# One transformer layer: MoBA and NSA attention plus mixture-of-experts feed-forward

A Trainium2 kernel in raw Bass, and a series of changes to it. Each change is traced through the code, then its result is given.

The kernel normalises 256 tokens, projects them by jobs that the tensor engine runs from weight chunks in `ring`, and walks 24 attention slots in a software pipeline. In each slot the tensor engine makes scores in PSUM, the vector engine adds a distance table and takes the minimum, the scalar engine exponentiates, and the tensor engine transposes and multiplies by the values. A routed feed-forward follows: for each expert a one-hot matrix gathers up to 64 tokens, the up and down weights stream through the twelve units of `ring`, and a weighted matrix adds the result back in PSUM. Every engine has its own instruction stream in one block, and counted semaphores such as `job_done`, `job_read`, `z_done` and `p_scaled` order the streams.

## The inputs

The reference program's inputs, by name, type and shape:

~~~text
x: float32 [1, 256, 1024]
attn_norm_g: float32 [1, 1024]
w_in: float32 [1, 1024, 2840]
cmp_pe_k: float32 [1, 32, 64]
cmp_pe_v: float32 [1, 32, 64]
cmp_w1_k: float32 [1, 2048, 64]
cmp_w2_k: float32 [1, 64, 64]
cmp_w1_v: float32 [1, 2048, 64]
cmp_w2_v: float32 [1, 64, 64]
w_out: float32 [1, 1024, 1024]
ffn_norm_g: float32 [1, 1024]
w_router: float32 [1, 1024, 32]
b_router: float32 [1, 32]
w_up: float32 [1, 32, 1024, 2048]
b_up: float32 [1, 32, 2048]
w_down: float32 [1, 32, 1024, 1024]
b_down: float32 [1, 32, 1024]
final_norm_g: float32 [1024]
~~~

## The kernel

This version passes the check below. Parts that the changes do not touch are left out, as marked.

~~~python
from contextlib import ExitStack
import concourse.bass as bass
from concourse import mybir
P = 128
ALU = mybir.AluOpType
ACT = mybir.ActivationFunctionType
AX = mybir.AxisListType
F32 = mybir.dt.float32
I32 = mybir.dt.int32
U32 = mybir.dt.uint32
ds = bass.ds
CAP = 64
BIG = 1e33
EPS = 1e-5
def hybrid_layer(nc, x, attn_norm_g, w_in, cmp_pe_k, cmp_pe_v, cmp_w1_k, cmp_w2_k, cmp_w1_v, cmp_w2_v, w_out,
                 ffn_norm_g, w_router, b_router, w_up, b_up, w_down, b_down, final_norm_g, out):
    _, S, D = x.shape
    E = w_router.shape[2]
    F = w_down.shape[2]
    HD = 64
    H = 8
    G = 2
    HG = H // G
    NT = S // P
    KD = D // P
    NC = (S - 32) // 16 + 1
    CMP_L = 32
    LP = CMP_L // 2
    TOPK = 4
    IN = w_in.shape[2]
    assert NT == 2 and KD == 8 and D == 1024 and F == 1024 and E == 32 and IN == 2840
    moba_slope = [2.0 ** (-8.0 * (2 * h + 1) / 16) for h in range(H)]
    nsa_slope = [2.0 ** (-8.0 * (2 * h + 2) / 16) for h in range(H)]
    nsa_order = [g * HG + j for j in range(HG) for g in range(G)]
    MORE = -(-S // CAP) - 1
    NOV = S * TOPK // (CAP + 1)
    CHUNK = 512
    chunk_width = [min(CHUNK, IN - c * CHUNK) for c in range(-(-IN // CHUNK))]
    UNITS = 12
    UNIT = 2048
    UP_UNITS = 8
    DOWN_UNITS = 4
    slots = [("moba", h) for h in range(H)] + [("slc", h) for h in nsa_order] + [("win", h) for h in nsa_order]
    NSLOT = len(slots)
    T_LAG, PV_LAG = 2, 3
    ZB = 4
    pre_jobs = ["mq0", "mk0"]
    slot_jobs = ["mv0", "mv1", "mq1", "mk1", "nq0", "kwvw", "vw1", "ksvs", "kcvc", "nq1"]
    jobs = pre_jobs + slot_jobs
    job_at = {n: i for i, n in enumerate(jobs)}
    last_job_of_chunk = {0: "mq1", 1: "mk1", 2: "mv1", 3: "nq1", 4: "kcvc", 5: "vw1"}
    CM1_SLOT, CM2_SLOT, CS_SLOT, CT_SLOT = 11, 13, 15, 19
    ctx = ExitStack()
    with ctx:
        def sb(name, shape, dt=F32):
            return ctx.enter_context(nc.sbuf_tensor(name, shape, dt))
        def sem(name):
            return ctx.enter_context(nc.semaphore(name))
        ps = ctx.enter_context(nc.psum_tensor("ps", [P, 8, 512], F32))
        ring = sb("ring", [P, UNITS, UNIT])
        wout = sb("wout", [P, KD, D])
        xt = sb("xt", [P, NT, D])
        xs = sb("xs", [P, NT, D])
        xT = sb("xT", [P, KD, S])
        ident = sb("ident", [P, P])
        upper = sb("upper", [P, P])
        ones = sb("ones", [P, P])
        prm = sb("prm", [48, P])
        prmT = sb("prmT", [P, 48])
        w2k = sb("w2k", [HD, HD])
        w2v = sb("w2v", [HD, HD])
        wr = sb("wr", [P, KD, E])
        br = sb("br", [P, E])
        sq_sum = sb("sq_sum", [P, 6])
        ms = sb("ms", [P, 6])
        root = sb("root", [P, 6])
        rstd = sb("rstd", [P, 6])
# ... lines 78 to 82 left out
        WORK = 13280
        work = sb("work", [P, WORK])
        at = [0]
        def carve(n, *dims):
            a = work[:, at[0]:at[0] + n]
            at[0] += n
            assert at[0] <= WORK
            if len(dims) == 2:
                return a.rearrange("p (a b) -> p a b", a=dims[0])
            if len(dims) == 3:
                return a.rearrange("p (a b c) -> p a b c", a=dims[0], b=dims[1])
            return a
# ... lines 95 to 111 left out
        R = [carve(2 * LP * 15, 2, LP, 15) for _ in range(2)]
# ... lines 113 to 128 left out
        iota_e = carve(32)
        iota_t = carve(128)
        lg = carve(64, 2, 32)
        top = carve(16, 2, 8)
# ... lines 133 to 141 left out
        M = carve(64, 2, 32)
        posp = carve(66, 2, 33)
        Wt = carve(66, 2, 33)
        WT = carve(256)
# ... lines 146 to 154 left out
        t2 = carve(512, 2, 256)
        t3 = carve(512, 2, 256)
        av = carve(512, 2, 256)
        aT = carve(512, 4, 128)
        yv = carve(512)
# ... lines 160 to 173 left out
        PJ = [0, 1]
        SB = [2, 3]
        TB = [4, 5]
        OB = [6, 7]
        XG, XTB = 0, 1
        UP = ps[:, 2:4, :]
        OUT = [[4, 5], [6, 7]]
# ... lines 181 to 189 left out
        ident_ready = sem("ident_ready")
        const_ready = sem("const_ready")
        pool_chain = sem("pool_chain")
        dist_ready = sem("dist_ready")
        tab_ready = sem("tab_ready")
        ctab_ready = sem("ctab_ready")
        iotas_ready = sem("iotas_ready")
        gfin_ready = sem("gfin_ready")
        prmT_ps = sem("prmT_ps")
# ... lines 199 to 254 left out
        up_used = sem("up_used")
        swi = sem("swi")
        sig_done = sem("sig_done")
        a_ready = sem("a_ready")
# ... lines 259 to 273 left out
        def win_unit(c, k):
            w = chunk_width[c]
            return ring[:, 2 * c + k // 4, (k % 4) * w:(k % 4) * w + w]
        def cmp_tokens(src, parity):
            return bass.AP(tensor=src.tensor, offset=src.offset + parity, ap=[list(src.ap[0]), [2, LP], [16, NC]])
        def head_of(slot):
            kind, h = slots[slot]
            if kind == "moba":
                b = (h % 2) * HD
                return (mqT[b:b + HD, h // 2, :], mkT[b:b + HD, h // 2, :],
                        lambda t: mv[:, t, h * HD:(h + 1) * HD], h * HD)
            g, j = h // HG, h % HG
            b = g * HD
            kT, v = (ksT, vs) if kind == "slc" else (kwT, vw)
            return nqT[b:b + HD, j, :], kT[b:b + HD, :], lambda t: v[:, t, b:b + HD], h * HD
        def score_jobs(slot):
            kind, h = slots[slot]
            if kind == "moba":
                need = ["mq0", "mk0"] if h < 4 else ["mq1", "mk1"]
            else:
                need = ["nq0" if h % HG < 2 else "nq1", "ksvs" if kind == "slc" else "kwvw"]
            return max(job_at[n] for n in need) + 1
        def value_jobs(slot):
            return job_at[{"moba": "mv1", "slc": "ksvs", "win": "vw1"}[slots[slot][0]]] + 1
        block = ctx.enter_context(nc.Block())
        @block.sync
        def _(sp):
            for n in range(NT):
                sp.dma_start(xt[:, n, :], x_v[n]).then_inc(x_in[n], 16)
            for c in (0, 1, 2, 3, 5, 4):
                w = chunk_width[c]
                for half in range(2):
                    sp.dma_start(ring[:, 2 * c + half, 0:4 * w].rearrange("p (k n) -> p k n", k=4),
                                 win_v[:, 4 * half:4 * half + 4, c * CHUNK:c * CHUNK + w])\
                      .then_inc(unit_in[2 * c + half], 16)
            def load_wout(n):
                sp.dma_start(wout[:, 2 * n:2 * n + 2, :], wout_v[:, 2 * n:2 * n + 2, :]).then_inc(wout_in[n], 16)
            def load_unit(e, u):
                if u < UP_UNITS:
                    sp.dma_start(ring[:, u, :], up_v[ds(e, 1), u].rearrange("a p f -> p (a f)"))\
                      .then_inc(unit_in[u], 16)
                else:
                    sp.dma_start(ring[:, u, :].rearrange("p (j d) -> p j d", j=2),
                                 down_v[ds(e, 1), u - UP_UNITS].rearrange("a p j d -> p (a j) d"))\
                      .then_inc(unit_in[u], 16)
            for n in range(1, 4):
                load_wout(n)
            for u in range(UNITS):
                if u == 6:
                    sp.wait_ge(cm1_done, 1)
                    load_wout(0)
                sp.wait_ge(job_done, job_at[last_job_of_chunk[u // 2]] + 1)
                load_unit(0, u)
            def load_expert(i, e):
                for u in range(UP_UNITS):
                    sp.wait_ge(up_used, UP_UNITS * (i - 1) + u + 1)
                    load_unit(e, u)
                for u in range(DOWN_UNITS):
                    sp.wait_ge(down_used, DOWN_UNITS * (i - 1) + u + 1)
                    load_unit(e, UP_UNITS + u)
            with sp.Fori(1, E) as i:
                load_expert(i, i)
            sp.wait_ge(ovi_ready, 1)
            more = sp.value_load(ovi[0:1, 2 * NOV:2 * NOV + 1], min_val=0, max_val=NOV)
            with sp.If(more > 0):
                with sp.Fori(0, more) as o:
                    e = sp.value_load(ovi[0:1, ds(o, 1)], min_val=0, max_val=E - 1)
                    load_expert(o + E, e)
            for n in range(NT):
                sp.wait_ge(fin_ready, n + 1)
                sp.dma_start(out_v[n], xs[:, n, :]).then_inc(out_sent, 16)
            sp.wait_ge(out_sent, 16 * NT)
        @block.gpsimd
        def _(pool):
            chain = [0]
            def link(ins):
                chain[0] += 1
                ins.then_inc(pool_chain, 1)
                pool.wait_ge(pool_chain, chain[0])
            link(pool.memset(ident[:], 0.0))
            pool.affine_select(out=ident[:], in_=ident[:], compare_op=ALU.not_equal, fill=1.0, base=0,
                               pattern=[[-1, P]], channel_multiplier=1).then_inc(ident_ready, 1)
            link(pool.iota(dist, pattern=[[-1, 2 * P]], base=P, channel_multiplier=1,
                           allow_small_or_imprecise_dtypes=True))
            pool.affine_select(out=dist, in_=dist, compare_op=ALU.is_ge, fill=BIG, base=P,
                               pattern=[[-1, 2 * P]], channel_multiplier=1).then_inc(dist_ready, 1)
            pool.wait_ge(dist_ready, 1)
            for h in range(H):
                pool.tensor_scalar(tabs[:, h, :], dist, moba_slope[h], None, ALU.mult).then_inc(tab_ready, 1)
            pool.memset(ones[:], 1.0).then_inc(const_ready, 1)
            pool.memset(upper[:], 1.0).then_inc(const_ready, 1)
            pool.memset(cz, 0.0).then_inc(const_ready, 1)
            pool.memset(hTv[0:HD], 0.0).then_inc(const_ready, 1)
            pool.memset(vc, 0.0).then_inc(const_ready, 1)
            pool.wait_ge(const_ready, 5)
            pool.affine_select(out=upper[:], in_=upper[:], compare_op=ALU.is_gt, fill=0.0, base=0,
                               pattern=[[1, P]], channel_multiplier=-1).then_inc(const_ready, 1)
            link(pool.iota(cdist, pattern=[[P, NT], [-16, 16]], base=-(CMP_L - 1), channel_multiplier=1,
                           allow_small_or_imprecise_dtypes=True))
            link(pool.tensor_scalar(cmask, cdist, 0.0, None, ALU.is_ge))
            link(pool.affine_select(out=cdist, in_=cdist, compare_op=ALU.is_ge, fill=BIG, base=-(CMP_L - 1),
                                    pattern=[[P, NT], [-16, 16]], channel_multiplier=1))
            for h in range(H):
                pool.tensor_scalar(ctab[:, :, h, :], cdist, nsa_slope[h], None, ALU.mult).then_inc(ctab_ready, 1)
            for n, h in enumerate(nsa_order):
                pool.wait_ge(z_done, n + 1)
                pool.tensor_scalar(tabs[:, n, :], dist, nsa_slope[h], None, ALU.mult).then_inc(tab_ready, 1)
            pool.wait_ge(proj_done, NT)
            pool.iota(iota_e, pattern=[[1, E]], base=0, channel_multiplier=0,
                      allow_small_or_imprecise_dtypes=True).then_inc(iotas_ready, 1)
            pool.iota(iota_t, pattern=[[0, 2], [1, CHUNK // 8]], base=1, channel_multiplier=0,
                      allow_small_or_imprecise_dtypes=True).then_inc(iotas_ready, 1)
            pool.iota(iota_o, pattern=[[1, NOV]], base=0, channel_multiplier=0,
                      allow_small_or_imprecise_dtypes=True).then_inc(iotas_ready, 1)
            pool.iota(more_k, pattern=[[CAP, MORE]], base=CAP, channel_multiplier=0,
                      allow_small_or_imprecise_dtypes=True).then_inc(iotas_ready, 1)
            pool.iota(ecol, pattern=[[0, 1]], base=0, channel_multiplier=1,
                      allow_small_or_imprecise_dtypes=True).then_inc(iotas_ready, 1)
            pool.memset(posp, 0.0).then_inc(iotas_ready, 1)
            pool.memset(Wt, 0.0).then_inc(iotas_ready, 1)
            pool.wait_ge(late_in, 32)
            pool.partition_broadcast(gfin, gfin[0:1, :], P).then_inc(gfin_ready, 1)
            if CAP < 64:
                pool.wait_ge(iotas_ready, 7)
                pool.memset(iota_t[:, CAP:64], -7.0).then_inc(iotas_ready, 1)
                pool.memset(iota_t[:, 64 + CAP:128], -7.0).then_inc(iotas_ready, 1)
        IOTAS = 7 if CAP == 64 else 9
        @block.scalar
        def _(act):
            act.dma_start(prm[0:8, :], attn_norm_g.rearrange("o (k p) -> (o k) p", p=P)).then_inc(prm_in, 16)
            act.dma_start(prm[8:16, :], ffn_norm_g.rearrange("o (k p) -> (o k) p", p=P)).then_inc(prm_in, 16)
            act.dma_start(prm[16:32, :], cmp_pe_k.rearrange("o (l t) d -> (o l) (t d)", t=2)).then_inc(prm_in, 16)
            act.dma_start(prm[32:48, :], cmp_pe_v.rearrange("o (l t) d -> (o l) (t d)", t=2)).then_inc(prm_in, 16)
            act.dma_start(w1k, cmp_w1_k.rearrange("o (c p) j -> p (o c) j", p=P)).then_inc(cmpw_in, 16)
            act.dma_start(w1v, cmp_w1_v.rearrange("o (c p) j -> p (o c) j", p=P)).then_inc(cmpw_in, 16)
            act.dma_start(w2k[:], cmp_w2_k[0]).then_inc(cmpw_in, 16)
            act.dma_start(w2v[:], cmp_w2_v[0]).then_inc(cmpw_in, 16)
            act.dma_start(wr[:], w_router.rearrange("o (k p) e -> p (o k) e", p=P)).then_inc(router_in, 16)
            act.dma_start(br[:], b_router[0:1, :].partition_broadcast(P).rearrange("p o e -> p (o e)"))\
               .then_inc(router_in, 16)
            def square(n, j, wait, value):
                act.wait_ge(wait, value)
                act.activation(xs[:, n, :], xt[:, n, :], ACT.Square, accum_out=sq_sum[:, j:j + 1])\
                   .then_inc(squared, 1)
            def sqrt(j):
                act.wait_ge(ms_ready, j + 1)
                act.activation(root[:, j:j + 1], ms[:, j:j + 1], ACT.Sqrt).then_inc(rooted, 1)
            for n in range(NT):
                square(n, n, x_in[n], 16)
                sqrt(n)
            def read_job(name):
                j = job_at[name]
                act.wait_ge(job_done, j + 1)
                b = ps[:, PJ[j % 2], :]
                if name in ("mq0", "mq1", "nq0", "nq1"):
                    dst = (mqT if name[0] == "m" else nqT)[:, 2 * int(name[2]):2 * int(name[2]) + 2, :]
                    act.activation(dst, b.rearrange("p (a q) -> p a q", a=2), ACT.Copy, scale=-HD ** -0.5)\
                       .then_inc(job_read, 1)
                elif name in ("mk0", "mk1"):
                    act.activation(mkT[:, 2 * int(name[2]):2 * int(name[2]) + 2, :],
                                   b.rearrange("p (a q) -> p a q", a=2), ACT.Copy).then_inc(job_read, 1)
                elif name in ("mv0", "mv1"):
                    act.activation(mv[:, int(name[2]), :], b, ACT.Copy).then_inc(job_read, 1)
                elif name == "kcvc":
                    act.wait_ge(r_ready, 4)
                    act.nop().then_inc(job_read, 1)
                elif name == "ksvs":
                    act.activation(ksT, b[:, 0:256], ACT.Copy)
                    act.activation(vs, b[:, 256:512].rearrange("p (t n) -> p t n", t=2), ACT.Copy)\
                       .then_inc(job_read, 1)
                elif name == "kwvw":
                    act.activation(kwT, b[:, 0:256], ACT.Copy)
                    act.activation(vw[:, 0, :], b[:, 256:384], ACT.Copy)
                    act.activation(gtmp[:, 0, :], b[:, 384:408], ACT.Exp, scale=-1.0).then_inc(job_read, 1)
                elif name == "vw1":
                    act.activation(vw[:, 1, :], b[:, 0:128], ACT.Copy)
                    act.activation(gtmp[:, 1, :], b[:, 128:152], ACT.Exp, scale=-1.0).then_inc(job_read, 1)
            for name in pre_jobs:
                read_job(name)
            for s in range(NSLOT + PV_LAG + 1):
# ... lines 454 to 459 left out
                if s < NSLOT:
# ... lines 461 to 464 left out
                    act.activation(zb[:, 128:384], zb[:, 128:384], ACT.Exp, bias=zmin[:, s % ZB, 1:2], scale=-1.0,
                                   accum_out=zsum[:, s % ZB, 1:2]).then_inc(exp_done, 1)
                if s < len(slot_jobs):
                    read_job(slot_jobs[s])
                if s == CM1_SLOT:
                    act.wait_ge(gelu_t, 1)
                    act.activation(hsq[0:HD, 0:62], ht[0:HD, 0:62], ACT.Exp, scale=-2.0 * 0.7978845608028654)\
                       .then_inc(gelu_exp, 1)
                if s == CM2_SLOT:
                    act.wait_ge(cm2_done, 1)
                    act.activation(kcT[:, 0:NC], ps[:, PJ[1], 0:NC], ACT.Copy)
                    act.wait_ge(const_ready, 6)
                    for a in range(HG):
                        k = slice(32 * a, 32 * a + 32)
# ... lines 479 to 501 left out
            def read_xg(b):
                act.wait_ge(xg_done, b + 1)
                act.activation(xg, ps[:, XG, :], ACT.Copy).then_inc(xg_read, 1)
            def sigmoid(b):
                act.wait_ge(swi, b * 3 + 1)
                act.activation(t2, t1, ACT.Sigmoid, scale=1.702).then_inc(sig_done, 1)
            def read_rest(b, prev):
                act.wait_ge(cT_done, b + 1)
                if prev:
                    act.wait_ge(comb_done, b)
                act.activation(cT, ps[:, XG, 0:256].rearrange("p (n q) -> p n q", n=2), ACT.Copy).then_inc(cT_read, 1)
                act.wait_ge(aT_done, b + 1)
                act.activation(aT[:, 0:2, :], UP[:, 0, 0:256].rearrange("p (a q) -> p a q", a=2), ACT.Copy)\
                   .then_inc(aT_read, 1)
                act.wait_ge(down_used, b * DOWN_UNITS + DOWN_UNITS)
                act.activation(yv, ps[:, XG, :], ACT.Copy).then_inc(y_read, 1)
            def load_brow(b, e):
                act.wait_ge(bias_used, b)
                act.dma_start(brow[0:1, :], bup_v[ds(e, 1), :]).then_inc(brow_in, 16)
# ... lines 521 to 547 left out
        def _(pe):
# ... lines 549 to 551 left out
            def transposes(n, k0, bank):
                for k in range(4):
                    t = pe.transpose(ps[:, bank, k * P:(k + 1) * P], xs[:, n, (k0 + k) * P:(k0 + k + 1) * P],
                                     ident[:, :])
                t.then_inc(xT_ps, 1)
# ... lines 557 to 566 left out
            def across(dst, c, lhs):
                for k in range(KD):
                    pe.wait_ge(unit_in[2 * c + k // 4], 16)
                    t = pe.matmul(dst, lhs(win_unit(c, k)), xT[:, k, :], start=(k == 0), stop=(k == KD - 1))
                return t
            def along(dst, c, n, lo, hi):
                for k in range(KD):
                    pe.wait_ge(unit_in[2 * c + k // 4], 16)
                    t = pe.matmul(dst, xT[:, k, n * P:(n + 1) * P], win_unit(c, k)[:, lo:hi],
                                  start=(k == 0), stop=(k == KD - 1))
                return t
            def job(name):
# ... lines 579 to 588 left out
                elif name[:2] == "nq":
                    for a in range(2):
                        o = (2 * int(name[2]) + a) * HD
                        for k in range(KD):
                            pe.wait_ge(unit_in[6 + k // 4], 16)
                            for g in range(G):
                                t = pe.matmul(b[g * HD:(g + 1) * HD, a * S:(a + 1) * S],
                                              win_unit(3, k)[:, g * S + o:g * S + o + HD], xT[:, k, :],
                                              start=(k == 0), stop=(k == KD - 1), skip_group_check=True)
                elif name == "kcvc":
                    for a in range(2):
                        t = across(b[:, a * S:(a + 1) * S], 4, lambda w: w[:, a * P:(a + 1) * P])
                elif name == "ksvs":
                    across(b[:, 0:S], 4, lambda w: w[:, 2 * P:3 * P])
                    for n in range(NT):
                        t = along(b[:, S + n * P:S + (n + 1) * P], 4, n, 3 * P, 4 * P)
                elif name == "kwvw":
                    across(b[:, 0:S], 5, lambda w: w[:, 0:P])
                    t = along(b[:, S:S + 152], 5, 0, P, 280)
                elif name == "vw1":
                    t = along(b[:, 0:152], 5, 1, P, 280)
                t.then_inc(job_done, 1)
            def scores(s):
                qT, kT, _, _ = head_of(s)
                pe.wait_ge(job_read, score_jobs(s))
                if s >= 2:
                    pe.wait_ge(z_done, s - 1)
                b = ps[:, SB[s % 2], :]
                pe.matmul(b[:, 0:P], qT[:, 0:P], kT[:, 0:P], start=True, stop=True)
                pe.matmul(b[:, P:P + S], qT[:, P:S], kT, start=True, stop=True).then_inc(s_done, 1)
            def turn(s):
                pe.wait_ge(p_scaled, s + 1)
                if s >= 2:
                    pe.wait_ge(pT_read, s - 1)
                for k in range(3):
                    t = pe.transpose(ps[:, TB[s % 2], k * P:(k + 1) * P], z[:, s % ZB, (0, P, 2 * P)[k]:][:, 0:P],
                                     ident[:, :])
                t.then_inc(pT_done, 1)
# ... lines 627 to 641 left out
            for s in range(NSLOT + PV_LAG + 1):
# ... lines 643 to 646 left out
                if s >= PV_LAG and s - PV_LAG < NSLOT:
                    values(s - PV_LAG)
                if s < len(slot_jobs):
                    job(slot_jobs[s])
                if s == CM1_SLOT:
                    pe.wait_ge(job_read, len(jobs))
# ... lines 653 to 717 left out
            pe.wait_ge(m_ready, 1)
            pe.wait_ge(const_ready, 6)
            b = ps[:, OUT[1][1], :]
            pe.matmul(b[:, 0:E], upper[:], M[:, 0, :], start=True, stop=True)
# ... lines 722 to 726 left out
            def gather(b, first=False):
                pe.wait_ge(pm_ready, b + 1)
                if not first:
                    pe.wait_ge(y_read, b - 1)
                for n in range(NT):
                    for h in range(2):
                        t = pe.matmul(ps[h * 64:(h + 1) * 64, XG, :], pm[:, n, :], xs[:, n, h * 512:(h + 1) * 512],
                                      start=(n == 0), stop=(n == 1), skip_group_check=True)
                t.then_inc(xg_done, 1)
            def gather_turn(b):
                pe.wait_ge(xg_read, b + 1)
                for j in range(4):
                    t = pe.transpose(ps[:, XTB, j * P:(j + 1) * P], xg[:, j * P:(j + 1) * P], ident[:, :])
                t.then_inc(xgT_done, 1)
            def up(b, prev):
                pe.wait_ge(xgT_read, b + 1)
                pe.wait_ge(brow_in, b * 16 + 16)
                if prev:
                    pe.wait_ge(aT_read, b * 2)
                for c in range(4):
                    t = pe.matmul(UP[(c % 2) * 64:(c % 2) * 64 + 64, c // 2, :], ones[0:1, 0:64],
                                  brow[0:1, c * 512:(c + 1) * 512], start=True, stop=False, skip_group_check=True)
                t.then_inc(bias_used, 1)
                for k in range(KD):
                    pe.wait_ge(unit_in[k], b * 16 + 32)
                    for c in range(4):
                        t = pe.matmul(UP[(c % 2) * 64:(c % 2) * 64 + 64, c // 2, :], xgT[:, k, :],
                                      ring[:, k, c * 512:(c + 1) * 512], start=False, stop=(k == KD - 1),
                                      skip_group_check=True)
                    t.then_inc(up_used, 1)
            def combine_turn(b, ahead):
                pe.wait_ge(pw_ready, b + 1)
                pe.wait_ge(xg_read, b + 1 + ahead)
                for n in range(NT):
                    t = pe.transpose(ps[:, XG, n * P:(n + 1) * P], pw[:, n, :], ident[:, :])
                t.then_inc(cT_done, 1)
            def act_turn(b):
                pe.wait_ge(a_ready, b + 1)
                for j in range(4):
                    t = pe.transpose(UP[:, j // 2, (j % 2) * P:(j % 2 + 1) * P], av[:, j // 2, (j % 2) * P:(j % 2 + 1) * P],
                                     ident[:, :])
                t.then_inc(aT_done, 1)
            def down(b):
                pe.wait_ge(aT_read, b * 2 + 2)
                pe.wait_ge(cT_read, b + 1)
                for u in range(DOWN_UNITS):
                    pe.wait_ge(unit_in[UP_UNITS + u], b * 16 + 32)
                    for j in range(2):
                        for h in range(2):
                            t = pe.matmul(ps[h * 64:(h + 1) * 64, XG, :],
                                          aT[:, 2 * (u // 2) + j, (u % 2) * 64:(u % 2) * 64 + 64],
                                          ring[:, UP_UNITS + u, j * D + h * 512:j * D + (h + 1) * 512],
                                          start=(u == 0 and j == 0), stop=(u == DOWN_UNITS - 1 and j == 1),
                                          skip_group_check=True)
                    t.then_inc(down_used, 1)
            def combine(b):
                pe.wait_ge(y_read, b + 1)
                for n in range(NT):
                    for h in range(2):
                        t = pe.matmul(ps[:, OUT[n][h], :], cT[h * 64:(h + 1) * 64, n, :], yv[h * 64:(h + 1) * 64, :],
                                      start=False, stop=True, skip_group_check=True)
                t.then_inc(comb_done, 1)
            gather(0, first=True)
            gather_turn(0)
            pe.wait_ge(w_ready, 1)
            for n in range(NT):
# ... lines 793 to 841 left out
        def _(dve):
            chain = [0]
            def link(ins):
                chain[0] += 1
                ins.then_inc(dve_chain, 1)
                dve.wait_ge(dve_chain, chain[0])
            def norm(n, j, ready=None):
                dve.wait_ge(squared, j + 1)
                dve.tensor_scalar(ms[:, j:j + 1], sq_sum[:, j:j + 1], 1.0 / D, EPS, ALU.mult, ALU.add)\
                   .then_inc(ms_ready, 1)
                dve.wait_ge(rooted, j + 1)
                link(dve.reciprocal(rstd[:, j:j + 1], root[:, j:j + 1]))
                if j < 4:
                    dve.tensor_scalar(xs[:, n, :], xt[:, n, :], rstd[:, j:j + 1], None, ALU.mult)\
                       .then_inc(xs_ready, 1)
            def read_xT(b, base, gain):
                n, half = b // 2, b % 2
                dve.wait_ge(xT_ps, base + b + 1)
                dve.tensor_tensor(xT[:, 4 * half:4 * half + 4, n * P:(n + 1) * P],
                                  ps[:, PJ[half], :].rearrange("p (k q) -> p k q", k=4),
                                  gain[:, 4 * half:4 * half + 4].unsqueeze(2).broadcast_to([P, 4, P]),
                                  ALU.mult).then_inc(xT_ready, 1)
# ... lines 864 to 870 left out
            def scale_p(s):
                kind, h = slots[s]
                dve.wait_ge(exp_done, s + 1)
                q = s % ZB
                link(dve.tensor_scalar(zrec[:, q, :], zsum[:, q, :], 1e-30, None, ALU.max))
                link(dve.reciprocal(zrec[:, q, :], zrec[:, q, :]))
                for n, (a, b) in enumerate(((0, 128), (128, 384))):
# ... lines 878 to 885 left out
            for s in range(NSLOT + PV_LAG + 1):
                if s < NSLOT:
# ... lines 888 to 893 left out
                    dve.tensor_tensor_reduce(z[:, q, 0:P], b[:, 0:P], tabs[:, s % H, P:2 * P], 1.0, 3e38,
                                             ALU.add, ALU.min, zmin[:, q, 0:1])
                    dve.tensor_tensor_reduce(z[:, q, P:3 * P], b[:, P:3 * P], tabs[:, s % H, :], 1.0, 3e38,
                                             ALU.add, ALU.min, zmin[:, q, 1:2]).then_inc(z_done, 1)
                if 1 <= s and s - 1 < NSLOT:
                    scale_p(s - 1)
                if s < len(slot_jobs) and slot_jobs[s] == "kcvc":
                    j = job_at["kcvc"]
                    dve.wait_ge(job_done, j + 1)
                    for i in range(2):
                        for lp in range(2):
                            for g in range(G):
                                src = ps[g * HD:(g + 1) * HD, PJ[j % 2], i * S:(i + 1) * S]
                                v = cmp_tokens(src, lp)
                                t = dve.tensor_tensor(
                                    R[i][lp * HD:(lp + 1) * HD, g, :, :], v,
                                    peT[i][lp * HD:(lp + 1) * HD, :].unsqueeze(2).broadcast_to([HD, LP, NC]),
                                    ALU.add)
                            t.then_inc(r_ready, 1)
                if s == H - 1:
                    dve.wait_ge(job_read, job_at["vw1"] + 1)
                    link(dve.tensor_scalar(gtmp, gtmp, 1.0, None, ALU.add))
                    link(dve.reciprocal(gates, gtmp))
                if s == CM1_SLOT:
                    dve.wait_ge(cm1_done, 1)
                    k = slice(0, HD)
                    link(dve.memset(hx[k, 0:62], 0.0))
                    dve.tensor_copy(hx[k, 0:30], ps[k, PJ[0], 0:30])
                    link(dve.tensor_copy(hx[k, 32:62], ps[k, PJ[0], 32:62]))
                    link(dve.tensor_tensor(hsq[k, 0:62], hx[k, 0:62], hx[k, 0:62], ALU.mult))
                    link(dve.tensor_scalar(hsq[k, 0:62], hsq[k, 0:62], 0.044715, 1.0, ALU.mult, ALU.add))
                    dve.tensor_tensor(ht[k, 0:62], hsq[k, 0:62], hx[k, 0:62], ALU.mult).then_inc(gelu_t, 1)
                if s == CM1_SLOT + 1:
                    dve.wait_ge(gelu_exp, 1)
                    k = slice(0, HD)
                    link(dve.tensor_scalar(hsq[k, 0:62], hsq[k, 0:62], 1.0, None, ALU.add))
                    link(dve.reciprocal(hsq[k, 0:62], hsq[k, 0:62]))
                    dve.tensor_tensor(hTk[k, 0:30], hsq[k, 0:30], hx[k, 0:30], ALU.mult).then_inc(gelu_done, 1)
                    dve.wait_ge(const_ready, 6)
                    for g in range(G):
                        o = 32 + NC * g
                        t = dve.tensor_tensor(hTv[k, g, :, 0:NC],
                                              hsq[k, o:o + NC].unsqueeze(1).broadcast_to([HD, 4, NC]),
                                              hx[k, o:o + NC].unsqueeze(1).broadcast_to([HD, 4, NC]), ALU.mult)
                    t.then_inc(gelu_done, 1)
                if s == CS_SLOT:
                    dve.wait_ge(cs_done, 1)
                    dve.wait_ge(ctab_ready, H)
                    cv = cz[:, :, :, 0:NC]
                    for g in range(G):
                        hs = slice(HG * g, HG * g + HG)
                        t = dve.tensor_tensor(cz[:, :, hs, 0:NC],
                                              ps[:, PJ[g], 0:256].rearrange("p (n h c) -> p n h c", n=2, h=HG)[:, :, :, 0:NC],
                                              ctab[:, :, hs, 0:NC], ALU.add)
                    link(t)
                    link(dve.tensor_reduce(cmin, cv, AX.X, ALU.min))
                    dve.tensor_tensor(cv, cv, cmin.unsqueeze(3).broadcast_to([P, 2, H, NC]), ALU.subtract)\
                       .then_inc(cz_ready, 1)
                if s == CS_SLOT + 1:
                    dve.wait_ge(cexp_done, 1)
                    cv = cz[:, :, :, 0:NC]
                    link(dve.tensor_tensor(cv, cv, cmask[:, :, 0:NC].unsqueeze(2).broadcast_to([P, 2, H, NC]),
                                           ALU.mult))
                    link(dve.tensor_reduce(csum, cv, AX.X, ALU.add))
                    link(dve.tensor_scalar(csum, csum, 1e-30, None, ALU.max))
                    link(dve.reciprocal(crec, csum))
                    link(dve.tensor_tensor(crec, crec, gates.rearrange("p n (h b) -> p n h b", b=3)[:, :, :, 0],
# ... lines 961 to 976 left out
            dve.wait_ge(router_in, 32)
            dve.wait_ge(iotas_ready, IOTAS)
            link(dve.tensor_tensor(lg, ps[:, OUT[1][0], 0:2 * E].rearrange("p (n e) -> p n e", n=2),
                                   br[:, :].unsqueeze(1).broadcast_to([P, 2, E]), ALU.add))
            dve.max(top[:, 0, :], lg[:, 0, :])
            link(dve.max(top[:, 1, :], lg[:, 1, :]))
            dve.max_index(topi[:, 0, :], top[:, 0, :], lg[:, 0, :])
            link(dve.max_index(topi[:, 1, :], top[:, 1, :], lg[:, 1, :]))
# ... lines 985 to 995 left out
            link(dve.scalar_tensor_tensor(out=posp[:, :, 0:E], in0=b[:, 0:2 * E].rearrange("p (n e) -> p n e", n=2),
                                          scalar=1.0, in1=M, op0=ALU.add, op1=ALU.mult))
            def pick(b, e, base=None, first=False):
                if not first:
                    dve.wait_ge(pw_ready, b)
                if base is None:
                    dve.tensor_scalar(pcol, posp[:, :, ds(e, 1)].rearrange("p n o -> p (n o)"), 0.0, None,
                                      ALU.subtract).then_inc(pcol_ready, 1)
                else:
                    dve.tensor_scalar(pcol, posp[:, :, ds(e, 1)].rearrange("p n o -> p (n o)"), base, None,
                                      ALU.subtract).then_inc(pcol_ready, 1)
                dve.wait_ge(pcol_ready, b + 1)
                for n in range(NT):
                    t = dve.tensor_scalar(pm[:, n, :], iota_t[:, 0:64], pcol[:, n:n + 1], None, ALU.is_equal)
                t.then_inc(pm_ready, 1)
            def weigh(b, e):
                for n in range(NT):
                    t = dve.tensor_scalar(pw[:, n, :], iota_t, pcol[:, n:n + 1],
                                          Wt[:, n, ds(e, 1)], ALU.is_equal, ALU.mult)
                t.then_inc(pw_ready, 1)
            def read_xgT(b):
                dve.wait_ge(xgT_done, b + 1)
                dve.tensor_tensor(xgT.rearrange("p (h j) t -> p j h t", h=2),
                                  ps[:, XTB, :].rearrange("p (j h t) -> p j h t", j=4, h=2),
                                  gfT.rearrange("p (h j) -> p j h", h=2).unsqueeze(3).broadcast_to([P, 4, 2, 64]),
                                  ALU.mult).then_inc(xgT_read, 1)
            def swiglu(b, between=None):
                dve.wait_ge(up_used, b * UP_UNITS + UP_UNITS)
                dve.tensor_scalar(t1, UP[:, :, 0:512:2], 7.0, None, ALU.min).then_inc(swi, 1)
                dve.tensor_scalar(t3, UP[:, :, 1:512:2], 7.0, -7.0, ALU.min, ALU.max).then_inc(swi, 1)
                dve.wait_ge(swi, b * 3 + 2)
                dve.scalar_tensor_tensor(out=t3, in0=t3, scalar=1.0, in1=t1, op0=ALU.add, op1=ALU.mult)\
                   .then_inc(swi, 1)
                dve.wait_ge(swi, b * 3 + 3)
                dve.wait_ge(sig_done, b + 1)
                dve.tensor_tensor(av, t3, t2, ALU.mult).then_inc(a_ready, 1)
            def read_aT(b):
                dve.wait_ge(aT_done, b + 1)
                dve.tensor_copy(aT[:, 2:4, :], UP[:, 1, 0:256].rearrange("p (a q) -> p a q", a=2))\
                   .then_inc(aT_read, 1)
            pick(0, 0, first=True)
            read_xgT(0)
            dve.wait_ge(te_ready, 1)
            link(dve.tensor_reduce(tsum, texp, AX.X, ALU.add))
            link(dve.reciprocal(trec, tsum))
            link(dve.tensor_tensor(tw, texp, trec.unsqueeze(2).broadcast_to([P, 2, TOPK]), ALU.mult))
            link(dve.tensor_tensor(hotw.rearrange("p n k e -> p (n k) e"), hot_v,
                                   tw.rearrange("p n k -> p (n k)").unsqueeze(2).broadcast_to([P, 2 * TOPK, E]),
                                   ALU.mult))
            dve.tensor_reduce(Wt[:, :, 0:E], hotw.rearrange("p n k e -> p n e k"), AX.X, ALU.add)\
               .then_inc(w_ready, 1)
            link(dve.tensor_copy(cnt[0:E], b[0:E, 64:65]))
            link(dve.tensor_tensor(flag[0:E], cnt[0:E].broadcast_to([E, MORE]), more_k[0:E], ALU.is_gt))
            dve.tensor_reduce(nflag[0:E], flag[0:E], AX.X, ALU.add).then_inc(nflag_ready, 1)
            dve.wait_ge(rank_done, 1)
            link(dve.tensor_copy(cnt[0:E], ps[0:E, OUT[0][0], 0:1]))
            link(dve.tensor_scalar(rank[0:E], more_k[0:E], 1.0 / CAP, -1.0, ALU.mult, ALU.add))
            link(dve.tensor_scalar(rank[0:E], rank[0:E], cnt[0:E], None, ALU.add))
            link(dve.tensor_tensor(Rsel[0:E], iota_o[0:E].unsqueeze(1).broadcast_to([E, MORE, NOV]),
# ... lines 1055 to 1106 left out
_INS = ['x', 'attn_norm_g', 'w_in', 'cmp_pe_k', 'cmp_pe_v', 'cmp_w1_k', 'cmp_w2_k', 'cmp_w1_v', 'cmp_w2_v', 'w_out',
        'ffn_norm_g', 'w_router', 'b_router', 'w_up', 'b_up', 'w_down', 'b_down', 'final_norm_g']
def kernel(**inputs):
# ... lines 1110 to 1115 left out
    for name in _INS:
        a = _np.ascontiguousarray(inputs[name])
        arrays[f"in_{name}_dram"] = a
        args.append(nc.dram_tensor(f"in_{name}_dram", a.shape, _mybir.dt.from_np(a.dtype), kind="ExternalInput").ap())
    shape = arrays["in_x_dram"].shape
    args.append(nc.dram_tensor("out_0_dram", shape, _mybir.dt.float32, kind="ExternalOutput").ap())
# ... lines 1122 to 1125 left out
~~~

## The check

Each version is built for the chip and then run in the instruction-level simulator with its race detector on. The run must end, and the outputs must be finite and agree with the reference within bounds. A version can fail by a data race (a PSUM bank conflict among them), a semaphore race, a deadlock, NaN or inf, wrong values, a read of memory that it has not written, or a refusal by the build. The simulator fills memory that was never written with NaN and refuses most reads of bytes that still belong to an earlier tile.

## Change 1, to the kernel above

~~~diff
--- before.py
+++ after.py
@@ -763,7 +763,7 @@
             def act_turn(b):
                 pe.wait_ge(a_ready, b + 1)
                 for j in range(4):
-                    t = pe.transpose(UP[:, j // 2, (j % 2) * P:(j % 2 + 1) * P], av[:, j // 2, (j % 2) * P:(j % 2 + 1) * P],
+                    t = pe.transpose(UP[:, 0, j * P:(j + 1) * P], av[:, j // 2, (j % 2) * P:(j % 2 + 1) * P],
                                      ident[:, :])
                 t.then_inc(aT_done, 1)
             def down(b):
~~~

The diff makes `act_turn` write its four transposes of `av` side by side into `UP[:, 0, :]` instead of two into each half of `UP`. Two things are to be checked: whether the four transposes into one bank leave each other's columns intact, and whether the columns that `read_rest` and `read_aT` copy into `aT` are those that `act_turn` wrote for them.

`UP` is `ps[:, 2:4, :]`, so `UP[:, 0, :]` is bank 2 with 512 fp32 columns. For `j` from 0 to 3 the targets are columns 0:128, 128:256, 256:384 and 384:512, which are disjoint and end with the bank. The Trainium skill's page "PSUM — Partial Sum Buffer" states that a starting write clears status bits and not data, and nothing accumulates here, so the four transposes leave each other intact.

`read_rest` copies `UP[:, 0, 0:256]` into `aT[:, 0:2, :]`, which are transposes 0 and 1. `read_aT` copies `UP[:, 1, 0:256]`, bank 3, into `aT[:, 2:4, :]`, while transposes 2 and 3 lie in bank 2, columns 256:512. Bank 3 still holds what `up` wrote for `c` of 2 and 3: projections before clamp and sigmoid, with tokens on partitions.

The wait on `aT_done` is met and the data are finite, so the copy proceeds. In `down`, units 2 and 3 use `aT` indices 2 and 3, so half of each contraction is wrong and `combine` adds it to the output.

Verdict: it gives wrong values.

Result: the version gave wrong values.

~~~text
output 0 (1, 256, 1024): relative error 3.851e-01 (under 2e-2 is asked for); farthest at (0, 202, 262): -7.6742095947265625 for -1.7677992582321167
~~~

## Change 2, to the kernel above

~~~diff
--- before.py
+++ after.py
@@ -929,7 +929,7 @@
                     link(dve.tensor_scalar(hsq[k, 0:62], hsq[k, 0:62], 1.0, None, ALU.add))
                     link(dve.reciprocal(hsq[k, 0:62], hsq[k, 0:62]))
                     dve.tensor_tensor(hTk[k, 0:30], hsq[k, 0:30], hx[k, 0:30], ALU.mult).then_inc(gelu_done, 1)
-                    dve.wait_ge(const_ready, 6)
+                    dve.wait_ge(const_ready, 5)
                     for g in range(G):
                         o = 32 + NC * g
                         t = dve.tensor_tensor(hTv[k, g, :, 0:NC],
~~~

The diff lowers the `const_ready` count that the vector engine awaits before writing `hTv` from 6 to 5. Two things are to be checked: whether a `const_ready` value of 5 implies that the memset of `hTv[0:HD]` has completed, and whether every reader of `upper` is ordered after its `affine_select` by a wait other than this one.

Five memsets raise `const_ready`: `ones`, `upper`, `cz`, `hTv[0:HD]` and `vc`. The pool engine then executes `pool.wait_ge(const_ready, 5)` before it issues the `affine_select` on `upper`, which supplies the sixth increment. The sixth therefore cannot stand in for a missing memset, and a value of 5 needs all five. The Trainium skill's page "GPSIMD Engine Reference" has an instruction complete only when all eight cores are done and their writes have landed, so the zeros of `hTv[0:HD]` are in place before the vector engine writes `hTv[k, g, :, 0:NC]` on the same 64 partitions. `cz`, which the vector engine writes at `CS_SLOT`, is also among the five.

`upper` is its own tensor, `sb("upper", [P, P])`, so writing `hTv` while the `affine_select` still runs touches none of its bytes. The printed reader is `pe.matmul(b[:, 0:E], upper[:], M[:, 0, :], start=True, stop=True)`, and the tensor engine executes its own `pe.wait_ge(const_ready, 6)` just before it. That wait carries the sixth increment independently of the vector engine.

Verdict: it passes the check.

Result: the version passed the check.

## Change 3, to the kernel above

~~~diff
--- before.py
+++ after.py
@@ -45,10 +45,10 @@
     T_LAG, PV_LAG = 2, 3
     ZB = 4
     pre_jobs = ["mq0", "mk0"]
-    slot_jobs = ["mv0", "mv1", "mq1", "mk1", "nq0", "kwvw", "vw1", "ksvs", "kcvc", "nq1"]
+    slot_jobs = ["mv0", "mv1", "mq1", "mk1", "nq0", "kcvc", "ksvs", "nq1", "kwvw", "vw1"]
     jobs = pre_jobs + slot_jobs
     job_at = {n: i for i, n in enumerate(jobs)}
-    last_job_of_chunk = {0: "mq1", 1: "mk1", 2: "mv1", 3: "nq1", 4: "kcvc", 5: "vw1"}
+    last_job_of_chunk = {0: "mq1", 1: "mk1", 2: "mv1", 3: "nq1", 4: "ksvs", 5: "vw1"}
     CM1_SLOT, CM2_SLOT, CS_SLOT, CT_SLOT = 11, 13, 15, 19
     ctx = ExitStack()
     with ctx:
~~~

The diff reorders `slot_jobs`, moving `kcvc` and `nq1` earlier and `kwvw` and `vw1` to the end, and names `ksvs` as the last job of chunk 4. Two things are to be checked: whether `last_job_of_chunk` names each chunk's final reader of `ring`, and whether `job_read` can reach `job_at["vw1"] + 1` without vector work issued after the wait at `s == H - 1`.

The new indices in `jobs` are `kcvc` 7, `ksvs` 8, `nq1` 9, `kwvw` 10 and `vw1` 11. Chunk 4 is read by `kcvc` and `ksvs`, so `ksvs` is last; chunk 3 ends with `nq1` and chunk 5 with `vw1`. Chunks 0 to 2 keep their names and positions. The table is right.

At `s == H - 1`, trip 7, the vector engine has written `z` for slots 0 to 7 and called `scale_p` for slots 0 to 6, so `p_scaled` stands at 7. It then waits for `job_read` of `job_at["vw1"] + 1`, which is 12. `vw1` is slot job 9: the tensor engine issues it in trip 9, and the scalar engine reads it in its trip 9 after `job_done` reaches 12.

With `T_LAG` 2, the tensor engine's trip 9 turns slot 7 ahead of that job, and `turn` waits for `p_scaled` 8. The eighth count belongs to `scale_p(7)`, in the vector engine's trip 8, behind its wait. `job_read` 12 needs `p_scaled` 8, and `p_scaled` 8 needs `job_read` 12, so neither engine moves.

Verdict: it deadlocks.

Result: the version deadlocked.

~~~text
DeadlockException: Deadlock detected!
simulate(): machine quiescent with 24 timeline(s) still parked — deadlock:
  core 0 I-1282: parked on SemWait { wait: SyncWait { sync_type: semaphore, id: 149, ant_name: Some("p_scaled"), wait_mode: sem_ge_imm, wait_value: Some(8), wait_reg: None }, receive_overhead_ns: 12 }
  core 0 I-2298: parked on SemWait { wait: SyncWait { sync_type: semaphore, id: 142, ant_name: Some("job_read"), wait_mode: sem_ge_imm, wait_value: Some(12), wait_reg: None }, receive_overhead_ns: 7 }
  core 0 I-2300: parked on DeviceAcquire { device: Engine { engine: DVE, component: WAIT_STAGE }, role: OTHER, parts: DeviceParts { mask: 65535, mode: 0 } }
  core 0 I-2303: parked on DeviceAcquire { device: Engine { engine: DVE, component: WAIT_STAGE }, role: OTHER, parts: DeviceParts { mask: 65535, mode: 0 } }
[cut]
~~~
